# A change to a kernel

A Trainium2 kernel in raw Bass. Each change is traced through the code before it is run; then its result is given, and at the end why.

## The inputs

From the reference program:

~~~python
D_MODEL = 1024
BATCH = 1
SEQ = 128
DEPTH = 1
DEC_BATCH = 1
DEC_SEQ = 512
PAST_LEN = 256
GRID_W = 64
D_CONV = 512
CONV_K = 31
D_MLSTM = 512
N_HEADS = 4
HEAD_DIM = D_MLSTM // N_HEADS
CHUNK = 64
N_GROUPS = 4
EXPERTS_PER_GROUP = 4
N_EXPERTS = N_GROUPS * EXPERTS_PER_GROUP
TOP_K_IN_GROUP = 2
D_EXPERT = 256
N_ADA = 6
EPS = 1e-6
N_IN = 2 * D_CONV + 4 * D_MLSTM + 4 * N_HEADS + 2 * D_MODEL
kernel_name = 'hybrid_conv_mlstm_hmoe_diffusion_step'
_drawn_inputs = setup_inputs
def setup_inputs(seed: int = 0) -> dict:
    key = jax.random.key(seed)
    ks = jax.random.split(key, 32)
    nrm = lambda k, shape, s: jax.random.normal(k, shape, jnp.float32) * s
    D = D_MODEL
    f_bias = jnp.linspace(3.0, 6.0, N_HEADS, dtype=jnp.float32)
    gate_sel = jnp.array([0.0, 1.0], jnp.float32)[None, None, :, None]
    b_gates = nrm(ks[12], (DEPTH, 2, 2, N_HEADS), 0.1) + gate_sel * f_bias
    return {
        'x_prompt': nrm(ks[0], (BATCH, SEQ, D), 1.0),
        'x_sample': nrm(ks[1], (DEC_BATCH, DEC_SEQ, D), 1.0),
        'state_C': nrm(ks[2], (DEC_BATCH, DEPTH, 2, N_HEADS, HEAD_DIM, HEAD_DIM), 0.3),
        'state_n': nrm(ks[3], (DEC_BATCH, DEPTH, 2, N_HEADS, HEAD_DIM), 0.3),
        'state_m': nrm(ks[4], (DEC_BATCH, DEPTH, 2, N_HEADS), 0.5),
        'c': nrm(ks[5], (DEC_BATCH, D), 1.0),
        'c_ctx': nrm(ks[6], (D,), 1.0),
        'norm1_g': 1.0 + nrm(ks[7], (DEPTH, D), 0.05),
        'w_ada': nrm(ks[8], (DEPTH, D, N_ADA * D), 0.5 * D ** -0.5),
        'b_ada': nrm(ks[9], (DEPTH, N_ADA * D), 0.02),
        'w_in': nrm(ks[10], (DEPTH, D, N_IN), D ** -0.5),
        'b_in': nrm(ks[11], (DEPTH, N_IN), 0.02),
        'b_gates': b_gates,
        'w_dw': nrm(ks[13], (DEPTH, CONV_K, D_CONV), CONV_K ** -0.5),
        'b_dw': nrm(ks[14], (DEPTH, D_CONV), 0.02),
        'conv_ln_g': 1.0 + nrm(ks[15], (DEPTH, D_CONV), 0.05),
        'conv_ln_b': nrm(ks[16], (DEPTH, D_CONV), 0.02),
        'w_conv_out': nrm(ks[17], (DEPTH, D_CONV, D), D_CONV ** -0.5),
        'mlstm_hn_g': 1.0 + nrm(ks[18], (DEPTH, D_MLSTM), 0.05),
        'w_mlstm_out': nrm(ks[19], (DEPTH, D_MLSTM, D), D_MLSTM ** -0.5),
        'w_o': nrm(ks[20], (DEPTH, D, D), D ** -0.5),
        'norm2_g': 1.0 + nrm(ks[21], (DEPTH, D), 0.05),
        'w_rg': nrm(ks[22], (DEPTH, D, N_GROUPS), D ** -0.5),
        'b_rg': nrm(ks[23], (DEPTH, N_GROUPS), 0.01),
        'w_re': nrm(ks[24], (DEPTH, D, N_EXPERTS), D ** -0.5),
        'b_re': nrm(ks[25], (DEPTH, N_EXPERTS), 0.01),
        'w_e_gate': nrm(ks[26], (DEPTH, N_EXPERTS, D, D_EXPERT), D ** -0.5),
        'w_e_up': nrm(ks[27], (DEPTH, N_EXPERTS, D, D_EXPERT), D ** -0.5),
        'w_e_down': nrm(ks[28], (DEPTH, N_EXPERTS, D_EXPERT, D), D_EXPERT ** -0.5),
        'norm_final_g': 1.0 + nrm(ks[29], (D,), 0.05),
    }
def setup_inputs(seed=0):
    import zlib
    import numpy as np
    out = dict(_drawn_inputs(seed))
    spreads = {}
    factors = {'state_C': 8.0,
     'state_n': 8.0,
     'state_m': 8.0,
     'b_dw': 8.0,
     'conv_ln_g': 6.649,
     'conv_ln_b': 7.014,
     'mlstm_hn_g': 8.0,
     'norm2_g': 2.88,
     'b_rg': 8.0,
     'b_re': 7.197}
    for name, (base, spread) in spreads.items():
        noise = np.random.default_rng([zlib.crc32(name.encode()), seed]).standard_normal(out[name].shape)
        drawn = base * np.exp(spread * noise) if base else spread * noise
        out[name] = __import__('jax').numpy.asarray(drawn.astype(out[name].dtype))
    for name, factor in factors.items():
        out[name] = (out[name] * factor).astype(out[name].dtype)
    return out
~~~

## The kernel

This version passes the check below. Parts that the changes do not touch are left out, as marked.

~~~python
from contextlib import ExitStack
import concourse.bass as bass
from concourse import mybir
P = 128
D = 1024
KT = D // P
TP, TL = 128, 512
T = TP + TL
NT = T // P
HALF = T // 2
H, HD = 4, 128
DI = H * HD
CT = DI // P
CK = 31
PADW = CK // 2
GW = 64
ROWS = TL // GW
PITCH = GW + PADW
U0 = PADW
U1 = PADW + TP + PADW
UW = U1 + ROWS * PITCH
YW = UW - 2 * PADW
NE, GE, NG = 16, 4, 4
DE = 256
CAP = P
OVER = 9
HEAD = 10
TAPS_LATE = HEAD + 3
PSUM_TAPS = (CK, CK, CK, CK - TAPS_LATE)
NB = NE + OVER
NS = NB + NB % 2
LATE = 2
# ... lines 33 to 38 stand in the diff
POOL_LOOP_AT = 11
SP_LOOP_AT = 15
THREE_UNTIL = POOL_LOOP_AT
FEWER = 2
ZERO_ROW = NS * CAP
LAST_BANK = (2, 0, 6, 4, 2)
CH = 2048
RING = 4
NGRP, GRP = 4, 32
NRAW_ADA = 8
NADA = 12
MP = 96
EPS = 1e-6
QS = HD ** -0.5
NEG = -1e30
ROUND = 1.5 * 2 ** 23
F32, F32R, BF16, I32 = mybir.dt.float32, mybir.dt.float32r, mybir.dt.bfloat16, mybir.dt.int32
ALU = mybir.AluOpType
ACT = mybir.ActivationFunctionType
AX = mybir.AxisListType.X
MUL, ADD, SUB, MAX, MIN = ALU.mult, ALU.add, ALU.subtract, ALU.max, ALU.min
V_CTX, V_C, V_G1, V_BSH, V_BSC, V_BA, V_BGA, V_BQ, V_BK, V_BV, V_BO, V_BMA, V_BMB, V_BDW, V_LG, V_LB, V_HN, NV = (
    0, 8, 16, 24, 32, 40, 44, 48, 52, 56, 60, 64, 72, 80, 84, 88, 92, 96)
C_A, C_GA, C_Q, C_K, C_V, C_O, C_IF = 0, 512, 1024, 1536, 2048, 2560, 3072
C_MA, C_MB = C_IF + 16, C_IF + 16 + D
def units():
    u = [("mod", n) for n in range(NRAW_ADA)]
    ada = iter(range(8, 8 + NADA))
    def z(kind, n, with_ada=True):
        for i in range(n):
            u.append((kind, i))
            if with_ada and kind not in ("gmb",) or (with_ada and i < 2):
                k = next(ada, None)
                if k is not None:
# ... lines 73 to 79 left out
    for i in range(4):
        u.append(("gmb", i))
        k = next(ada, None)
        if k is not None:
# ... lines 84 to 126 left out
def build(nc, a, out):
# ... lines 128 to 137 left out
    ident = keep("ident", [P, P])
    identb = keep("identb", [P, P], BF16)
    ones = keep("ones", [P, P])
# ... lines 141 to 152 left out
    rms = keep("rms", [P, 32])
    bqs = keep("bqs", [P, CT])
    lgs = keep("lgs", [P, CT])
    K = 1024
    spans = []
    def place(name, at, shape, dt=F32):
        with ExitStack() as s:
            if at:
                s.enter_context(nc.sbuf_tensor(f"gap_{name}", [P, int(at)], mybir.dt.uint8))
            t = s.enter_context(nc.sbuf_tensor(name, shape, dt))
        return t
# ... lines 164 to 254 left out
    tokcol = place("tokcol", R0 + 4 * K + 576, [P, 1])
    down_h = place("down_h", 20 * K, [P, 2, CH], F32R)
    down_l = [place("down_l0", 130 * K, [P, CH], F32R), place("down_l1", 36 * K, [P, CH], F32R),
              place("down_l2", 60 * K, [P, CH], F32R)]
    down_raw = [place("down_raw0", 130 * K, [P, CH]), place("down_raw1", 36 * K, [P, CH]),
                place("down_raw2", 60 * K, [P, CH])]
    third_l = place("third_l", 44 * K, [P, 2, CH], F32R)
    third_raw = place("third_raw", 44 * K, [P, 2, CH])
    xh = place("xh", 68 * K, [P, 2, KT, P], F32R)
    xl = place("xl", 76 * K, [P, 2, KT, P], F32R)
    xg = place("xg", 84 * K, [P, 2, D])
    yy = place("yy", 92 * K, [P, 2, D])
    sil = place("sil", CV0, [P, DE])
    act_ = place("act", CV0 + K, [P, DE])
    slot_b = place("slot_b", CV0 + 4 * K, [P, 2], I32)
    ah = place("ah", CV0 + 2 * K, [P, 2, P], F32R)
    al = place("al", CV0 + 3 * K, [P, 2, P], F32R)
    tick = place("tick", CV0 + 4 * K + 64, [P, 3], I32)
    bg2 = place("bg2", R0 + 5 * K, [P, 2, D])
    g2row = place("g2row", 76 * K, [P, D])
    g2bias = place("g2bias", R0 + 5 * K, [2, D])
    gfb = place("gfb", R0 + 13 * K, [P, D])
    ysum = place("ysum", 44 * K, [P, NT, D])
    yx = place("yx", 186 * K, [P, NT - APART, D])
    onehot = [place("onehot0", 64 * K, [P, NT, P], F32R), place("onehot1", 125 * K + 256, [P, NT, P], F32R)]
    tokf = place("tokf", R0 + 3 * K + 256, [P, LATE])
    tokrel = place("tokrel", R0 + 3 * K + 288, [P, LATE, NT])
# ... lines 282 to 287 stand in the diff
    rexp = [plane(0, NG), plane(1, 1)]
    psum = top.enter_context(nc.psum_tensor("psum", [P, 8, 512], F32))
    flat = psum[:, :, :].rearrange("p b n -> p (b n)")
    x_in = [sem(f"x_in{i}") for i in range(NT)]
    vec_in, gw_in, late_in = sem("vec_in"), sem("gw_in"), sem("late_in")
    c_in, lo_early = sem("c_in"), sem("lo_early")
    more_in = [sem(f"more_in{i}") for i in range(RING)]
    state_in = [sem(f"state_in{i}") for i in range(2)]
    raw_in = [sem(f"raw_in{i}") for i in range(RING)]
    gate2_unit_in = [x_in[n] for n in range(4)]
    consts = sem("consts")
    down_in = [*(sem(f"down_in{i}") for i in range(2)), more_in[2]]
    hi_done = sem("hi_done")
    lo_done = sem("lo_done")
    hi_part, lo_part, lo_late = sem("hi_part"), sem("lo_part"), sem("lo_late")
    h_free = sem("h_free")
    z_done = sem("z_done")
    z_free = sem("z_free")
    act_step = sem("act_step")
    dve_step = sem("dve_step")
    pe_start, cols_done = sem("pe_start"), sem("cols_done")
    x_ss, x_inv, x_rstd, x_scaled = sem("x_ss"), sem("x_inv"), sem("x_rstd"), sem("x_scaled")
    xt_turned, xt_free = sem("xt_turned"), sem("xt_free")
    zeroed, cs_done, pick_done = sem("zeroed"), sem("cs_done"), sem("pick_done")
    gate_in, wg_hi, wg_lo = sem("gate_in"), sem("wg_hi"), sem("wg_lo")
    tiny_done, mods_in = sem("tiny_done"), sem("mods_in")
    mod_st = sem("mod_st")
# ... lines 315 to 331 left out
    o_done = sem("o_done")
    conv_step, ln_pe, ln_cent, ln_sq, ln_inv, ln_rstd, ln_norm, ln_y = (
        sem(n) for n in ("conv_step", "ln_pe", "ln_cent", "ln_sq", "ln_inv", "ln_rstd", "ln_norm", "ln_y"))
    sga_done = sem("sga_done")
    b_hi, b_lo = sem("b_hi"), sem("b_lo")
    ab_done, ab_free = sem("ab_done"), sem("ab_free")
    m_sum, m_hi, m_lo = sem("m_sum"), sem("m_hi"), sem("m_lo")
    mrow_in, mrow_done, mod2_st = sem("mrow_in"), sem("mrow_done"), sem("mod2_st")
    mod_in, gate2_in = sem("mod_in"), sem("gate2_in")
    lgt_pe, lgt_done = sem("lgt_pe"), sem("lgt_done")
    x2_in, x2_done = sem("x2_in"), sem("x2_done")
    wo_done, wo_free = sem("wo_done"), sem("wo_free")
    h2_ss, h2_inv, h2_rstd, h2_dve, h2_pe, h2_ev, lg_done = (
        sem(n) for n in ("h2_ss", "h2_inv", "h2_rstd", "h2_dve", "h2_pe", "h2_ev", "lg_done"))
    h2_st = sem("h2_st")
    rt_x, rt_exp, rt_pe = sem("rt_x"), sem("rt_exp"), sem("rt_pe")
    picked, hots, slots, tables = sem("picked"), sem("hots"), sem("slots"), sem("tables")
    e_hi, e_lo, d_hi, d_lo, e_used = (sem(n) for n in ("e_hi", "e_lo", "d_hi", "d_lo", "e_used"))
    slot_set = sem("slot_set")
    xg_in = [sem(f"xg_in{i}") for i in range(2)]
    xt_done, x_hi, x_lo = sem("xt_done"), sem("x_hi"), sem("x_lo")
    gu_done, sil_done, act_done, at_done, a_hi, a_lo = (
        sem(n) for n in ("gu_done", "sil_done", "act_done", "at_done", "a_hi", "a_lo"))
    y_act, y_dve = sem("y_act"), sem("y_dve")
    y_st = [sem(f"y_st{i}") for i in range(2)]
    yg_in = [sem(f"yg_in{i}") for i in range(NT)]
# ... lines 358 to 363 stand in the diff
             (V_LB, a["conv_ln_b"][0]), (V_HN, a["mlstm_hn_g"][0])]
    def wsrc(kind, i):
        if kind == "mod":
            block, half = divmod(i, 2)
            c = D * (block % 2) + 512 * (block // 2)
            return a["w_ada"][0, 512 * half:512 * half + 512, c:c + 512].rearrange("(k p) n -> p k n", p=P)
        if kind == "ada":
            return a["w_ada"][0, :, i * 256:(i + 1) * 256].rearrange("(k p) n -> p k n", p=P)
        if kind in WCOL:
            c = WCOL[kind] + i * 256
            return a["w_in"][0, :, c:c + 256].rearrange("(k p) n -> p k n", p=P)
        if kind in ("wc", "wm"):
            w = a["w_conv_out" if kind == "wc" else "w_mlstm_out"]
            return w[0, :, i * 512:(i + 1) * 512].rearrange("(k p) n -> p k n", p=P)
        return a["w_o"][0, :, i * 256:(i + 1) * 256].rearrange("(k p) n -> p k n", p=P)
    def chunk(t, slot, rows):
        return t[:, slot, :].rearrange("p (k n) -> p k n", k=rows)
    def lat(plane, width):
        return conv[:, plane, width:width + ROWS * PITCH].rearrange("p (r w) -> p r w", w=PITCH)[:, :, 0:GW]
    def ab_bank(n):
        return 2 * ((len(TILES) + n) % 2)
    def wo_bank(n):
        return (ab_bank(14) + n) % 4
    def head_psum(h):
        at = (6, 4)[h % 2] * 512
        return flat[:, at:at + T]
# ... lines 390 to 412 left out
    def with_high(pe, dst, terms):
        for k, (lh, ll, rh) in enumerate(terms):
            pe.matmul(dst, lh, rh, start=(k == 0), stop=False)
            pe.matmul(dst, ll, rh, start=False, stop=False)
    def with_low(pe, dst, terms):
        for k, (lh, rl) in enumerate(terms):
            mm = pe.matmul(dst, lh, rl, start=False, stop=(k == len(terms) - 1))
        return mm
    def load_mod(eng, j, dst, landed):
        for v in range(2):
            eng.dma_start(dst[:, v, :], mod2_d[v:v + 1, j * D:(j + 1) * D].to_broadcast([P, D])).then_inc(landed, 16)
    def h2_out(act, t):
        if t >= 2:
            act.wait_ge(lgt_pe, t - 1)
        for q in range(2):
            act.wait_ge(h2_pe, 2 * t + q + 1)
            act.activation(h2t[:, t % 2, 4 * q:4 * q + 4, :],
                           psum[:, 5 + q, :].rearrange("p (k n) -> p k n", k=4), ACT.Copy).then_inc(h2_ev, 1)
    def logits_out(act, t):
        act.wait_ge(lgt_pe, t + 1)
        act.activation(lgt[:, t, :], psum[:, 4, 0:P], ACT.Copy).then_inc(lgt_done, 1)
    def routing(dve, then):
# ... lines 435 to 470 left out
        then(dve.tensor_tensor_scan(incl, ones[:, 0:NE], ov, 0.0, MUL, ADD))
# ... lines 472 to 495 left out
        dve.tensor_scalar(slot_i[:, :], r1[:, 17, 0:NS], float(EMPTY * P), None, ADD).then_inc(slots, 1)
# ... lines 497 to 552 left out
    def experts_pool(pool):
        pool.wait_ge(picked, 2)
        pool.tensor_tensor(ob[:, :, :, 1, :], obh[:, :, :, :], toff[:, :, :].unsqueeze(1).to_broadcast([P, 2, NT, NS]),
                           MUL).then_inc(consts, 1)
        pool.wait_ge(h2_st, 16 * (NT + 1))
        pool.wait_ge(slots, 1)
# ... lines 559 to 574 left out
            gather(s, slot_b[:, s:s + 1])
        def low(s, b):
            pool.wait_ge(d_hi, b + 1)
            n = buffer(b, s)
            pool.tensor_tensor(down_l[n][:, :], down_raw[n][:, :], down_h[:, s, :].bitcast(F32), SUB).then_inc(d_lo, 1)
        for b in range(3):
            known_gather(b)
        for b in range(POOL_LOOP_AT):
            known_gather(b + 3)
            low(b % 2, b)
        pairs = pair_count(pool)
        with pool.Fori(POOL_LOOP_AT // 2, pairs - 2) as p:
            for b, s, _ in pair_slots(p):
                counted_gather(1 - s, b + 3)
                low(s, b)
        counted_gather(0, 2 * pairs)
        low(1, 2 * pairs - 3)
        low(0, 2 * pairs - 2)
        low(1, 2 * pairs - 1)
        pool.wait_ge(y_st[0], 16 * (pairs + FILL))
        pool.wait_ge(y_st[1], 16 * (pairs - 1 + FILL))
        pool.wait_ge(xt_done, 4 * pairs + 2)
        carry(2, row_i[:, 0, 0:1])
        def rows_back(t, i, dst):
            pool.indirect_dma_start(out=dst, out_offset=None, in_=y_d,
                                    in_offset=bass.IndirectOffsetOnAxis(ap=row_i[:, t, i:i + 1], axis=0),
                                    bounds_check=ZERO_ROW).then_inc(yg_in[t], 16)
# ... lines 602 to 607 stand in the diff
        def gate_inputs():
            sp.wait_ge(consts, 14)
            sp.dma_start(y_d[ZERO_ROW:ZERO_ROW + 1, :].rearrange("o (a b) -> o a b", b=P // 2),
                         mask[0:1, 0, :].bitcast(F32).unsqueeze(1).to_broadcast([1, 2 * D // P, P // 2])).then_inc(h2_st, 16)
            for d in range(2):
                for f in range(2):
                    rows = slice(32 * d, 32 * d + H)
                    c = C_IF + 8 * d + 4 * f
                    sp.dma_start(gbias[rows, 2 * f:2 * f + 1], a["b_in"][0, c:c + H].rearrange("(h o) -> h o", o=1)).then_inc(gate_in, 16)
                    sp.dma_start(gbias[rows, 2 * f + 1:2 * f + 2], a["b_gates"][0, d, f].rearrange("(h o) -> h o", o=1)).then_inc(gate_in, 16)
                sp.dma_start(m0[rows, :], a["state_m"][0, 0, d].rearrange("(h o) -> h o", o=1)).then_inc(gate_in, 16)
        def late_rows():
            sp.wait_ge(mrow_done, 1)
            sp.dma_start(mod2_d.rearrange("v (p c) -> p v c", p=MP), mrow[0:MP, :, :]).then_inc(mod2_st, 16)
            sp.wait_ge(mod2_st, 16)
            sp.wait_ge(b_lo, 8)
            sp.dma_start(g2bias[:, :], a["b_ada"][0:1, 5 * D:6 * D].to_broadcast([2, D])).then_inc(mod2_st, 16)
            for j, dst in enumerate((bg1, bsh, bsc)):
                load_mod(sp, j, dst, mod_in)
            sp.wait_ge(zeroed, 2)
            sp.dma_start(wr[:, :, 0:NG], a["w_rg"][0].rearrange("(p k) n -> p k n", p=P)).then_inc(late_in, 16)
            sp.dma_start(wr[:, :, NG:20], a["w_re"][0].rearrange("(p k) n -> p k n", p=P)).then_inc(late_in, 16)
            sp.dma_start(rb[:, 0:NG], a["b_rg"][0:1, :].to_broadcast([P, NG])).then_inc(late_in, 16)
            sp.dma_start(rb[:, NG:20], a["b_re"][0:1, :].to_broadcast([P, NE])).then_inc(late_in, 16)
        for t in range(NT):
            src = a["x_prompt"][0] if t == 0 else a["x_sample"][0, (t - 1) * P:t * P, :]
            sp.dma_start(x5[:, t, :], src).then_inc(x_in[t], 16)
# ... lines 635 to 657 left out
        def gate_up(b, s, pick):
            n = buffer(b, s)
            for c, name in enumerate(("w_e_gate", "w_e_up")):
# ... lines 661 to 667 left out
                dst, landed = (third_raw[:, c, :], more_in[c]) if n == 2 else (w_raw[:, 2 * n + c, :], raw_in[2 * n + c])
                sp.dma_start(dst.rearrange("p (k n) -> p k n", k=KT), pick(a[name], "(p k) n -> p k n")).then_inc(landed, 16)
# ... lines 670 to 687 left out
            sp.dma_start(chunk(w_more, n, KT), wsrc("ada", NRAW_ADA + NADA + n)).then_inc(gate2_unit_in[n], 16)
        gate2_unit(0)
        gate2_unit(1)
        gate_up(0, 0, own(0))
        for t in range(3):
            h2_store(t)
        gate2_unit(2)
        gate2_unit(3)
        gate_up(1, 1, own(1))
        for t in range(3, NT):
            h2_store(t)
        gate_up(2, 0, own(2))
        sp.wait_ge(x2_done, NT)
        down_weights(1, 1, own(1))
        sp.wait_ge(lg_done, 1)
        down_weights(0, 0, own(0))
        sp.wait_ge(h2_st, 16 * (NT + 1))
        down_weights(2, 0, own(2))
        gate_up(3, 1, own(3))
        for b in range(4, SP_LOOP_AT):
            gate_up(b, b % 2, own(b))
            down_weights(b - 1, 1 - b % 2, own(b - 1))
        pairs = pair_count(sp)
        with sp.Fori(SP_LOOP_AT // 2, pairs) as p:
            for b, s, _ in pair_slots(p):
                gate_up(b, s, by_table(b))
                down_weights(b - 1, 1 - s, by_table(b - 1))
        down_weights(2 * pairs, 0, by_table(2 * pairs))
        for t in range(NT):
# ... lines 717 to 723 stand in the diff
    def _(pool):
        def diagonal(t):
            pool.affine_select(out=t[:, :], in_=t[:, :], compare_op=ALU.not_equal, fill=1.0, base=0,
                               pattern=[[-1, P]], channel_multiplier=1).then_inc(consts, 1)
        pool.memset(ident[:, :], 0.0).then_inc(consts, 1)
        pool.wait_ge(consts, 1)
        diagonal(ident)
        pool.memset(gbias[:, :], 0.0).then_inc(consts, 1)
        pool.memset(m0[:, :], 0.0).then_inc(consts, 1)
        pool.memset(wgh[:, :, :].bitcast(F32), 0.0).then_inc(consts, 1)
        pool.memset(wgl[:, :, :].bitcast(F32), 0.0).then_inc(consts, 1)
        pool.memset(ones[:, :], 1.0).then_inc(consts, 1)
        pool.memset(onesb[:, :], 1.0).then_inc(consts, 1)
        pool.memset(identb[:, :], 0.0).then_inc(consts, 1)
        pool.memset(mask[:, :, :], 0.0).then_inc(consts, 1)
        pool.memset(conv[:, :, :], 0.0).then_inc(consts, 1)
        pool.wait_ge(consts, 11)
        diagonal(identb)
        pool.affine_select(out=mask[:, 0, :], in_=mask[:, 0, :], compare_op=ALU.is_ge, fill=NEG, base=0,
                           pattern=[[1, P]], channel_multiplier=-1).then_inc(consts, 1)
        pool.affine_select(out=mask[:, 1, :], in_=mask[:, 1, :], compare_op=ALU.is_ge, fill=NEG, base=0,
                           pattern=[[-1, P]], channel_multiplier=1).then_inc(consts, 1)
        for g in range(NRAW_ADA, LOW_BY_DVE[0]):
            if g == UNIT_AT["v", 0] - 1:
                pool.wait_ge(h_lo, KT)
                pool.memset(gz[0:64, 5, :], 1.0).then_inc(consts, 1)
                pool.wait_ge(consts, 15)
                pool.memset(gz[0:32, 5, 0:T:P], 0.0).then_inc(consts, 1)
                pool.memset(gz[32:64, 5, P - 1:T:P], 0.0).then_inc(consts, 1)
                pool.wait_ge(consts, 17)
# ... lines 754 to 760 left out
    def _(pe):
        def turn(dst, src, n=P):
            return pe.transpose(dst, src, ident[0:n, 0:n])
        pe.wait_ge(consts, 2)
# ... lines 765 to 819 left out
        def first_high(k):
# ... lines 821 to 825 left out
            for j, tile in enumerate(FIRST):
                w = w_h[:, NRAW_ADA % RING, k * 256 + j * P:k * 256 + (j + 1) * P]
                for r in (hh, hl):
                    for q in range(2):
                        pe.matmul(psum[:, bank_of(tile) + q, 0:HALF], w, r[:, k, q * HALF:(q + 1) * HALF],
                                  start=(k == 0 and r is hh), stop=False)
# ... lines 832 to 837 left out
        def first_units():
            pe.wait_ge(consts, 8)
# ... lines 840 to 853 left out
            pe.wait_ge(consts, 12)
# ... lines 855 to 887 left out
        def gates_turn():
# ... lines 889 to 896 left out
            for ci, (h, d) in enumerate(CHAINS):
                col = 64 + 32 * d + h
                mm = pe.matmul(psum[:, 7, ci * NT:(ci + 1) * NT], ident[64:128, col:col + 1].to_broadcast([64, P]),
# ... lines 900 to 956 left out
        def channel_sums(n):
# ... lines 958 to 962 left out
            for q in range(2):
                mm = pe.matmul(psum[:, 4 + q, 0:YW // 2], ones[:, :], lnr[:, q * (YW // 2):(q + 1) * (YW // 2)],
# ... lines 965 to 1092 left out
        def gate2_products(n):
# ... lines 1094 to 1100 left out
            mm = pe.matmul(psum[0:GRP, n // 2, (n % 2) * 256:(n % 2 + 1) * 256], ident[0:2, 0:GRP],
# ... lines 1102 to 1117 left out
        for n in range(2 * NT):
            if n == 0:
                pe.wait_ge(consts, 18)
# ... lines 1121 to 1171 left out
                mm = pe.matmul(psum[:, 2 - 2 * v + q, :], pick[:, v:v + 1].to_broadcast([P, P]), g2row[:, q * 512:(q + 1) * 512],
                               start=True, stop=True)
            mm.then_inc(z_done, 1)
        keep_clock(4, 3)
        pe.wait_ge(z_free, len(TILES) + 4)
        turn_x(0, 0, 0)
        pe.wait_ge(hots, 2)
        for n in range(2 * NT):
            mm = pe.matmul(psum[:, 6, 4 * NS:7 * NS], oa[:, n // NT, n % NT, :], obw[:, :, n, :],
                           start=(n == 0), stop=(n == 2 * NT - 1))
        mm.then_inc(rt_pe, 1)
        for b in range(LOOP_AT):
            slot(b, b % 2, b // 2, b == 0)
        pairs = pair_count(pe)
        with pe.Fori(LOOP_AT // 2, pairs - 1) as p:
            for one in pair_slots(p):
                slot(*one)
        slot(*pair_slots(pairs - 1)[0])
        slot(*pair_slots(pairs - 1)[1], last=True)
        def add_rows(t, late, q, start=False, stop=False):
            cols = slice(q * 512, (q + 1) * 512)
            for rows in (y_hi, y_lo):
                mm = pe.matmul(psum[:, LAST_BANK[t] + q, :], onehot[late][:, t, :], rows[late][:, cols],
                               start=(start and rows is y_hi), stop=(stop and rows is y_lo))
            return mm
        def add_gathered(t, stop):
# ... lines 1198 to 1209 stand in the diff
        pe.wait_ge(y_dve, 2 * pairs + 1)
        for q in range(2):
            add_rows(0, 0, q, start=True)
        down(0, 2 * pairs, last=True)
        for q in range(2):
            add_rows(1, 0, q, start=True)
        for t in range(NT):
            if t == 4:
                pe.wait_ge(f_gated, 1)
            if t > 1:
                for q in range(2):
                    add_rows(t, 0, q, start=True)
            if t == 0:
                add_gathered(t, False)
            for q in range(2):
                if t == 0:
                    pe.wait_ge(y_dve, 2 * pairs + 2 + q)
                mm = add_rows(t, 1, q, stop=(t == 0))
            if t:
                mm = add_gathered(t, True)
            mm.then_inc(f_both, 1)
    @block.scalar
    def _(act):
        def raw_hi(g):
            raw_landed(act, g)
            if NRAW_ADA < g < NRAW_ADA + RING:
                chunk_used(act, g - RING - 1)
            act.activation(w_h[:, g % RING, :], w_raw[:, g % RING, :], ACT.Copy).then_inc(hi_done, 1)
# ... lines 1238 to 1248 left out
        for t in range(BY_ACT):
            act.wait_ge(x_in[t], 16)
            act.activation(junk[:, t, :], x5[:, t, :], ACT.Square, accum_out=rms[:, t:t + 1]).then_inc(x_ss, 1)
        act.wait_ge(consts, 7)
        act.activation(rms[:, 31:32], ones[:, 0:1], ACT.Sqrt)
        act.wait_ge(x_inv, 1)
        act.activation(rms[:, 8:8 + NT], rms[:, 8:8 + NT], ACT.Sqrt).then_inc(x_rstd, 1)
        def gate_weights():
            act.wait_ge(consts, 6)
            act.wait_ge(gw_in, 16)
            for d in range(2):
                for f in range(2):
                    act.activation(wgh[:, :, 64 * f + 32 * d:64 * f + 32 * d + H],
                                   wgr[:, :, 8 * d + 4 * f:8 * d + 4 * f + H], ACT.Copy).then_inc(wg_hi, 1)
        def input_turned(t):
            for q in range(2):
                n = 2 * t + q
                act.wait_ge(xt_turned, n + 1)
                act.activation(xt[:, 4 * q:4 * q + 4, t * P:(t + 1) * P],
                               psum[:, 2 + n % 2, :].rearrange("p (k n) -> p k n", k=4), ACT.Copy).then_inc(xt_free, 1)
# ... lines 1269 to 1274 left out
        def turned(kind, h):
# ... lines 1276 to 1278 left out
            dst = vtok[:, h, :, 0:HD] if kind == "v" else ktok[:, h, :, :]
            act.activation(dst, src, ACT.Copy).then_inc(turn_free, 1)
        def gates():
            act.wait_ge(gate_abs, 1)
            act.activation(gz[0:64, 2, :], gz[0:64, 2, :], ACT.Exp, scale=-1.0).then_inc(act_step, 1)
            act.wait_ge(act_step, 1)
            act.activation(gz[0:64, 2, :], gz[0:64, 2, :], ACT.Ln, bias=1.0).then_inc(gate_ln, 1)
        def gates2():
# ... lines 1287 to 1291 left out
            act.activation(gz[0:64, 3, :], gz[0:64, 3, :], ACT.Exp, scale=-1.0).then_inc(gate_rows, 1)
# ... lines 1293 to 1298 left out
        def high_part(g, part):
            cols = slice(part * (CH // 2), (part + 1) * (CH // 2))
            raw_landed(act, g)
            act.activation(w_h[:, g % RING, cols], w_raw[:, g % RING, cols],
                           ACT.Copy).then_inc(hi_done if part else hi_part, 1)
        def state_share(ci, i):
# ... lines 1305 to 1308 left out
            act.activation(inter[:, :], psum[:, 7, 0:HD + 1], ACT.Copy,
                           scale=tokg[:, 1, c, col:col + 1]).then_inc(t_done, 1)
# ... lines 1311 to 1315 left out
        def chain(ci):
# ... lines 1317 to 1333 left out
            if d == 0:
# ... lines 1335 to 1337 left out
                act.activation(st[:, :], flat[:, 6 * 512:6 * 512 + T], ACT.Copy).then_inc(st_free, 1)
# ... lines 1339 to 1351 left out
        def evacuate(tile, kind, i):
# ... lines 1353 to 1368 left out
            if (kind, i) == ("gmb", 7):
                act.wait_ge(ln_y, CT)
                act.wait_ge(o_done, H)
                for c in range(CT):
                    act.wait_ge(h_free, c + 1)
                    act.activation(hh[:, c, 0:TP], conv[:, accp(c), 0:TP], ACT.Copy)
                    act.activation(hh[:, c, TP:T].rearrange("p (r w) -> p r w", w=GW), lat(accp(c), U1 - U0), ACT.Copy).then_inc(b_hi, 1)
                for h in range(H):
# ... lines 1377 to 1380 left out
                    act.activation(hh[:, CT + h, :], hmt[:, h, :], ACT.Copy).then_inc(b_hi, 1)
            act.wait_ge(z_done, tile + 1)
            bias = lambda base: vcol[:, base + i:base + i + 1]
            def z(dst, func, base, **more):
                act.activation(halves(dst), pair(tile), func, bias=bias(base), **more).then_inc(z_free, 1)
            if kind == "ada":
                if i > NRAW_ADA:
                    act.wait_ge(mod_st, 32 * (i - NRAW_ADA))
                act.activation(modrow[:, :], psum[:, bank_of(tile), 0:256], ACT.Copy).then_inc(z_free, 1)
# ... lines 1390 to 1395 left out
            elif kind == "gate":
# ... lines 1397 to 1401 left out
                act.activation(vtok[:, :, :, HD], ones[:, 0:H * NT].rearrange("p (h t) -> p h t", h=H), ACT.Copy)
# ... lines 1403 to 1413 left out
            elif kind == "q":
                act.wait_ge(u_done, CT)
                act.activation(halves(qt[:, i, :]), pair(tile), ACT.Identity, bias=bqs[:, i:i + 1],
                               scale=QS).then_inc(z_free, 1)
# ... lines 1418 to 1421 left out
            elif kind == "o":
# ... lines 1423 to 1425 left out
                for h in ((), (0, 1), (2, 3), ())[i]:
                    act.wait_ge(hn_pe, h + 1)
                    act.activation(hmt[:, h, :], head_psum(h), ACT.Copy,
                                   scale=vcol[:, V_HN + h:V_HN + h + 1]).then_inc(hmt_done, 1)
                if i == 3:
                    act.activation(sga[:, :, :], sga[:, :, :], ACT.Sigmoid).then_inc(sga_done, 1)
            elif kind == "gmb":
# ... lines 1433 to 1440 left out
                if i == 3:
                    act.wait_ge(ln_inv, 1)
                    act.activation(lnr[:, :], lnr[:, :], ACT.Sqrt).then_inc(ln_rstd, 1)
                    for c in range(CT):
                        act.wait_ge(ln_norm, c + 1)
                        act.activation(conv[:, accp(c), 0:YW], conv[:, accp(c), 0:YW], ACT.Silu,
                                       bias=vcol[:, V_LB + c:V_LB + c + 1], scale=vcol[:, V_LG + c:V_LG + c + 1]).then_inc(ln_y, 1)
        def mod_out(block):
# ... lines 1449 to 1451 left out
            act.activation(modrow8[:, :], psum[:, block % 2, :], ACT.Copy).then_inc(z_free, 1)
        def mod_cols(block):
            act.wait_ge(tiny_done, block + 1)
            act.activation(mods[:, block, :], psum[:, block % 2, 0:8], ACT.Copy).then_inc(mods_in, 1)
        def first_half(part):
            cols = slice(part * (CH // 2), (part + 1) * (CH // 2))
            raw_landed(act, NRAW_ADA)
            chunk_used(act, 0)
            act.activation(w_h[:, NRAW_ADA % RING, cols], w_raw[:, NRAW_ADA % RING, cols],
                           ACT.Copy).then_inc(hi_done if part else hi_part, 1)
        def input_high(k):
            act.wait_ge(h_mod, k + 1)
            act.activation(hh[:, k, :], xt[:, k, :], ACT.Copy).then_inc(h_hi, 1)
# ... lines 1465 to 1489 left out
        for g, (kind, i) in enumerate(UNITS):
# ... lines 1491 to 1493 left out
            if (kind, i) == ("o", 0):
                act.wait_ge(hn_inv, 1)
                act.activation(hrs[:, 1, :], hrs[:, 1, :], ACT.Sqrt).then_inc(hn_rstd, 1)
# ... lines 1497 to 1504 left out
            if kind == "wc":
                for m in range(4 * i, 4 * i + 4):
                    act.wait_ge(m_sum, m + 1)
                    act.activation(mh[:, m, :], mrg[:, m % 2, 0, :], ACT.Copy).then_inc(m_hi, 1)
# ... lines 1509 to 1513 left out
        def w_hi(s, b, u, c):
            n = buffer(b, s)
            landed = 16 * loads(b, s, u)
            if c == 2:
                act.wait_ge(down_in[n], landed + 16 * (n == 2))
                act.activation(down_h[:, s, :], down_raw[n][:, :], ACT.Copy).then_inc(d_hi, 1)
            else:
# ... lines 1521 to 1524 left out
                act.activation(w_h[:, 2 * s + c, :], raw_of(b, s, c), ACT.Copy).then_inc(e_hi, 1)
        for t in range(NT):
            act.wait_ge(x2_done, t + 1)
            act.activation(hsqr[:, :], x2[:, t, :], ACT.Square, accum_out=rms[:, 16 + t:17 + t]).then_inc(h2_ss, 1)
            act.wait_ge(h2_inv, t + 1)
            act.activation(rms[:, 24 + t:25 + t], rms[:, 24 + t:25 + t], ACT.Sqrt).then_inc(h2_rstd, 1)
# ... lines 1531 to 1539 left out
        act.dma_start(gfb[:, :], a["norm_final_g"].rearrange("(o n) -> o n", o=1).to_broadcast([P, D])).then_inc(gate2_in, 16)
        def gate2_rows(n):
            act.wait_ge(z_done, len(TILES) + 2 * n + 2)
            act.activation(g2row[:, n * 512:(n + 1) * 512], psum[:, n, :], ACT.Copy).then_inc(z_free, 1)
# ... lines 1544 to 1551 left out
        for v in range(2):
            act.wait_ge(z_done, len(TILES) + 5 + v)
            act.activation(bg2[:, v, :].rearrange("p (q n) -> p q n", q=2), psum[:, 2 - 2 * v:4 - 2 * v, :],
                           ACT.Copy).then_inc(z_free, 1)
        def x_high(s, b, q, first=False):
# ... lines 1557 to 1559 left out
            act.activation(xh[:, s, 4 * q:4 * q + 4, :], psum[:, 2 + q, :].rearrange("p (k n) -> p k n", k=4),
                           ACT.Copy).then_inc(x_hi, 1)
        def a_high(b, first=False):
# ... lines 1563 to 1565 left out
            act.activation(ah[:, :, :], psum[:, 4, 0:DE].rearrange("p (j n) -> p j n", j=2), ACT.Copy).then_inc(a_hi, 1)
        def y_left(s, j, b, first=False):
# ... lines 1568 to 1570 left out
            act.activation(yy[:, s, 0:512], psum[:, 5, :], ACT.Copy).then_inc(y_act, 1)
        def late_high(late, b):
            act.wait_ge(e_used, b + 1)
            for q in range(2):
                act.activation(y_hi[late][:, q * 512:(q + 1) * 512], psum[:, 5 + q, :], ACT.Copy).then_inc(y_act, 1)
# ... lines 1576 to 1583 left out
            early = b if isinstance(b, int) else 2
            if early > 0:
                a_high(b - 1, early == 1)
            if not last:
                for q in range(2):
                    x_high(1 - s, b + 1, q, early == 0)
            if early >= 2:
                store_y(s, b - 2)
            if not last:
                for c in range(2):
                    w_hi(1 - s, b + 1, u + s, c)
            act.wait_ge(gu_done, b + 1)
            if early > 0:
                act.wait_ge(act_done, b)
            act.activation(sil[:, :], psum[:, s, 0:DE], ACT.Silu).then_inc(sil_done, 1)
            w_hi(s, b, u, 2)
            if last:
                late_high(0, b - 1)
            elif early > 0:
                y_left(1 - s, u - 1 + s, b - 1, early == 1)
        for b in range(LOOP_AT):
            slot(b, b % 2, b // 2)
        pairs = pair_count(act)
        with act.Fori(LOOP_AT // 2, pairs - 1) as p:
            for one in pair_slots(p):
                slot(*one)
        slot(*pair_slots(pairs - 1)[0])
# ... lines 1611 to 1621 stand in the diff
            act.wait_ge(state_st[ci % 2], states_out(ci))
    @block.vector
    def _(dve):
        steps = [0]
        def then(ins):
            steps[0] += 1
            ins.then_inc(dve_step, 1)
            dve.wait_ge(dve_step, steps[0])
        dve.memset(cs[:, :, :], 0.0).then_inc(zeroed, 1)
        dve.wait_ge(consts, 2)
        dve.tensor_reduce(pick[:, :], ident[:, :].rearrange("p (j v) -> p v j", j=NGRP), AX, ADD).then_inc(pick_done, 1)
        for t in range(BY_ACT, NT):
            dve.wait_ge(x_in[t], 16)
            then(dve.scalar_tensor_tensor(out=junk[:, t, :], in0=x5[:, t, :], scalar=1.0, in1=x5[:, t, :], op0=MUL, op1=MUL,
                                          accum_out=rms[:, t:t + 1]))
        dve.wait_ge(x_ss, BY_ACT)
        then(dve.tensor_scalar(rms[:, 8:8 + NT], rms[:, 0:NT], 1.0 / D, EPS, MUL, ADD))
        dve.reciprocal(rms[:, 8:8 + NT], rms[:, 8:8 + NT]).then_inc(x_inv, 1)
        dve.wait_ge(x_rstd, 1)
        for t in range(NT):
            dve.tensor_scalar(x5[:, t, :], x5[:, t, :], rms[:, 8 + t:9 + t], None, MUL).then_inc(x_scaled, 1)
        dve.wait_ge(pe_start, 2)
        dve.tensor_copy(vcol[:, :], psum[:, 6, 128:128 + NV])
        dve.tensor_copy(taps[:, :], psum[:, 6, 256:256 + CK * CT]).then_inc(cols_done, 1)
        dve.wait_ge(cols_done, 1)
        dve.tensor_scalar(bqs[:, :], vcol[:, V_BQ:V_BQ + CT], QS, None, MUL)
        def early_low(n):
            g = EARLY_LOW[n]
# ... lines 1650 to 1682 left out
        for d in range(2):
            for f in range(2):
                dst = slice(64 * f + 32 * d, 64 * f + 32 * d + H)
                dve.tensor_tensor(wgl[:, :, dst], wgr[:, :, 8 * d + 4 * f:8 * d + 4 * f + H],
                                  wgh[:, :, dst].bitcast(F32), SUB).then_inc(wg_lo, 1)
# ... lines 1688 to 1716 left out
        dve.wait_ge(consts, 11)
# ... lines 1718 to 1734 left out
        dve.wait_ge(consts, 17)
# ... lines 1736 to 1739 left out
        for dirn in (fwd, bwd):
            dve.tensor_tensor_scan(dirn(2, 0, T), dirn(5, 0, T), dirn(1, 0, T), 0.0, MUL, ADD)
            dve.tensor_tensor_scan(dirn(3, 0, TP), dirn(1, 0, TP), dirn(0, 0, TP), 0.0, ADD, MAX)
            start = m0[0:32, :] if dirn is fwd else m0[32:64, :]
# ... lines 1744 to 1747 left out
        dve.tensor_tensor(stacked[:, :], ident[:, 0:64], ident[:, 64:P], ADD)
# ... lines 1749 to 1787 left out
        def low_part(j, part):
            g = LOW_BY_DVE[j]
            cols = slice(part * (CH // LOW_PARTS), (part + 1) * (CH // LOW_PARTS))
            if part < LOW_PARTS // 2:
# ... lines 1792 to 1799 left out
        for n in range(NSTEP):
# ... lines 1801 to 1806 left out
            if ci % 2:
                for part in ((), (), (0, 1), (2,), (3,))[i]:
                    low_part(ci // 2, part)
# ... lines 1810 to 1929 left out
        then(dve.tensor_tensor_scan(iota[:, :], ones[:, :], ones[:, :], -1.0, MUL, ADD))
        then(dve.tensor_tensor(tmp[:, 0, 0:P], ident[:, :], iota[:, :], MUL))
# ... lines 1932 to 1951 left out
        for t in range(NT):
# ... lines 1953 to 1955 left out
            then(dve.tensor_scalar(rms[:, 24 + t:25 + t], rms[:, 16 + t:17 + t], 1.0 / D, EPS, MUL, ADD))
            dve.reciprocal(rms[:, 24 + t:25 + t], rms[:, 24 + t:25 + t]).then_inc(h2_inv, 1)
            dve.wait_ge(h2_rstd, t + 1)
            then(dve.scalar_tensor_tensor(out=h2[:, t, :], in0=x2[:, t, :], scalar=rms[:, 24 + t:25 + t],
# ... lines 1960 to 2026 left out
                w_lo(1 - s, b + 1, 1)
            if last:
                late_low_rows(0, b - 1, b)
            elif early > 0:
                y_right(1 - s, u - 1 + s, b - 1, early == 1)
        for b in range(LOOP_AT):
            slot(b, b % 2, b // 2)
        pairs = pair_count(dve)
        with dve.Fori(LOOP_AT // 2, pairs - 1) as p:
            for one in pair_slots(p):
                slot(*one)
        slot(*pair_slots(pairs - 1)[0])
        slot(*pair_slots(pairs - 1)[1], last=True)
        a_low(2 * pairs)
        dve.wait_ge(d_hi, 2 * pairs + 1)
        dve.tensor_tensor(down_l[0][:, :], down_raw[0][:, :], down_h[:, 0, :].bitcast(F32), SUB).then_inc(d_lo, 1)
        def gathered_sum(t):
            dve.wait_ge(yg_in[t], 32)
            second = xg[:, t, :] if t < APART else yx[:, t - APART, :]
            dve.tensor_tensor(ysum[:, t, :], ysum[:, t, :], second, ADD).then_inc(hots, 1)
        gathered_sum(0)
        late_low_rows(1, 2 * pairs, 2 * pairs + 2)
        gathered_sum(1)
        dve.wait_ge(gate2_in, 16)
        dve.wait_ge(z_free, len(TILES) + 4)
        def last_norm(t):
            dve.wait_ge(f_rstd, t + 1)
            width = D if t < NT - 1 else D // 2
            for c in range(0, D, width):
                dve.scalar_tensor_tensor(out=yo[:, t, c:c + width], in0=yo[:, t, c:c + width], scalar=rms[:, 8 + t:9 + t],
                                         in1=gfb[:, c:c + width], op0=MUL, op1=MUL).then_inc(f_out, 1)
        for t in range(NT + 1):
            if t == 2:
                gathered_sum(3)
            if t < NT:
                dve.wait_ge(f_both, t + 1)
                dve.tensor_tensor(yo[:, t, :], flat[:, LAST_BANK[t] * 512:LAST_BANK[t] * 512 + D], bg2[:, min(t, 1), :], MUL).then_inc(f_gated, 1)
            if t:
                dve.wait_ge(f_ss, t)
                then(dve.tensor_scalar(rms[:, 7 + t:8 + t], rms[:, t - 1:t], 1.0 / D, EPS, MUL, ADD))
                dve.reciprocal(rms[:, 7 + t:8 + t], rms[:, 7 + t:8 + t]).then_inc(f_inv, 1)
# ... lines 2068 to 2074 stand in the diff
        "b_gates", "w_dw", "b_dw", "conv_ln_g", "conv_ln_b", "w_conv_out", "mlstm_hn_g", "w_mlstm_out", "w_o", "norm2_g",
        "w_rg", "b_rg", "w_re", "b_re", "w_e_gate", "w_e_up", "w_e_down", "norm_final_g"]
_OUTS = [("y_prompt", (1, TP, D)), ("y_sample", (1, TL, D)), ("new_C", (1, 1, 2, H, HD, HD)), ("new_n", (1, 1, 2, H, HD)),
         ("new_m", (1, 1, 2, H))]
def kernel(**inputs):
    import numpy as np
    import concourse.bacc as bacc
    from concourse.bass_utils import run_bass_kernel_spmd
    nc = bacc.Bacc("TRN2", target_bir_lowering=False, num_devices=1)
    arrays, a, out = {}, {}, {}
    for name in _INS:
        x = np.ascontiguousarray(inputs[name])
        arrays[f"in_{name}"] = x
        a[name] = nc.dram_tensor(f"in_{name}", x.shape, mybir.dt.from_np(x.dtype), kind="ExternalInput").ap()
    for name, shape in _OUTS:
        out[name] = nc.dram_tensor(f"out_{name}", shape, F32, kind="ExternalOutput").ap()
    build(nc, a, out)
    r = run_bass_kernel_spmd(nc, [arrays], core_ids=[0])
    return tuple(r.results[0][f"out_{name}"] for name, _ in _OUTS)
~~~

## The check

Each version is built for the chip and then run in the instruction-level simulator with its race detector on. The run must end, and the outputs must be finite and agree with the reference within bounds. A version can fail by a data race, a semaphore race, a deadlock, NaN or inf, wrong values, a read of memory that it has not written, or a refusal by the build. The simulator fills memory that was never written with NaN and refuses most reads of bytes that still belong to an earlier tile.

## Change 1, to the kernel above

~~~diff
--- before.py
+++ after.py
@@ -33,6 +33,8 @@
 FILL_AT = NE - LATE
 APART = 2
 SUMMED = {0: 4, 1: 5, 3: 6}
+POOL_SUMMED = {2: 1, 4: 2}
+SCALED_BY_ACT = 3
 FILL = (NS - FILL_AT) // 2
 EMPTY = 16
 LOOP_AT = 13
@@ -282,6 +284,7 @@
     y_of = lambda t, s: t[:, s, :, :].rearrange("p k n -> p (k n)")
     y_hi, y_lo = [y_of(xh, 1), y_of(xh, 0)], [y_of(xl, 1), y_of(xl, 0)]
     yo = place("yo", 138 * K, [P, NT, D])
+    yg = place("yg", 158 * K, [P, SCALED_BY_ACT, D])
     fsq = place("fsq", 84 * K, [P, D])
     hsqr = place("hsqr", 76 * K, [P, D])
     plane = lambda n, w: r1[:, n, 0:NT * w].rearrange("p (t w) -> p t w", w=w)
@@ -358,6 +361,8 @@
     f_both, f_gated, f_sum, f_ss, f_inv, f_rstd, f_out = (
         sem(n) for n in ("f_both", "f_gated", "f_sum", "f_ss", "f_inv", "f_rstd", "f_out"))
     f_st = sem("f_st")
+    pool_sum, POOL_SUM = consts, 18
+    f_gain, F_GAIN = slots, 1
     VROWS = [(V_CTX, a["c_ctx"]), (V_C, a["c"][0]), (V_G1, a["norm1_g"][0]),
              (V_BSH, a["b_ada"][0, 0:2 * D]), (V_BA, a["b_in"][0, C_A:C_Q]), (V_BQ, a["b_in"][0, C_Q:C_IF]),
              (V_BMA, a["b_in"][0, C_MA:C_MB + D]), (V_BDW, a["b_dw"][0]), (V_LG, a["conv_ln_g"][0]),
@@ -602,6 +607,18 @@
         for t in range(NT):
             rows_back(t, 0, ysum[:, t, :])
             rows_back(t, 1, xg[:, t, :] if t < APART else yx[:, t - APART, :])
+        def rows_summed(t):
+            pool.wait_ge(yg_in[t], 32)
+            pool.tensor_tensor(ysum[:, t, :], ysum[:, t, :], yx[:, t - APART, :], ADD).then_inc(pool_sum, 1)
+        def final_gain(t):
+            pool.wait_ge(f_sum, t + 1)
+            pool.tensor_tensor(yg[:, t, :], yo[:, t, :], gfb[:, :], MUL).then_inc(f_gain, 1)
+        rows_summed(2)
+        pool.wait_ge(gate2_in, 16)
+        final_gain(0)
+        rows_summed(4)
+        for t in range(1, SCALED_BY_ACT):
+            final_gain(t)
     block = top.enter_context(nc.Block())
     @block.sync
     def _(sp):
@@ -717,7 +734,7 @@
             sp.wait_ge(f_out, t + 1)
             dst = out["y_prompt"][0] if t == 0 else out["y_sample"][0, (t - 1) * P:t * P, :]
             if t < NT - 1:
-                sp.dma_start(dst, yo[:, t, :]).then_inc(f_st, 16)
+                sp.dma_start(dst, (yg if t < SCALED_BY_ACT else yo)[:, t, :]).then_inc(f_st, 16)
         sp.dma_start(dst[:, 0:D // 2], yo[:, NT - 1, 0:D // 2]).then_inc(f_st, 16)
         sp.wait_ge(f_st, 16 * (NT + 1))
     @block.gpsimd
@@ -1198,12 +1215,10 @@
             if t in SUMMED:
                 pe.wait_ge(hots, SUMMED[t])
             else:
-                pe.wait_ge(yg_in[t], 32)
-            parts = (ysum[:, t, :],) if t in SUMMED else (ysum[:, t, :], yx[:, t - APART, :])
+                pe.wait_ge(pool_sum, POOL_SUM + POOL_SUMMED[t])
             for q in range(2):
-                for part in parts:
-                    mm = pe.matmul(psum[:, LAST_BANK[t] + q, :], ident[:, :], part[:, q * 512:(q + 1) * 512],
-                                   start=False, stop=(stop and part is parts[-1]))
+                mm = pe.matmul(psum[:, LAST_BANK[t] + q, :], ident[:, :], ysum[:, t, q * 512:(q + 1) * 512],
+                               start=False, stop=stop)
             return mm
         turn_act(2 * pairs)
         pe.wait_ge(hots, 3)
@@ -1611,11 +1626,18 @@
         slot(*pair_slots(pairs - 1)[1], last=True)
         a_high(2 * pairs)
         late_high(1, 2 * pairs)
+        act.activation(rms[:, 31:32], ones[:, 0:1], ACT.Sqrt)
+        def final_scale(t):
+            act.wait_ge(f_gain, F_GAIN + t + 1)
+            act.wait_ge(f_rstd, t + 1)
+            act.activation(yg[:, t, :], yg[:, t, :], ACT.Copy, scale=rms[:, 8 + t:9 + t]).then_inc(f_out, 1)
         for t in range(NT):
             act.wait_ge(f_sum, t + 1)
             act.activation(fsq[:, :], yo[:, t, :], ACT.Square, accum_out=rms[:, t:t + 1]).then_inc(f_ss, 1)
             act.wait_ge(f_inv, t + 1)
             act.activation(rms[:, 8 + t:9 + t], rms[:, 8 + t:9 + t], ACT.Sqrt).then_inc(f_rstd, 1)
+            if 1 <= t <= SCALED_BY_ACT:
+                final_scale(t - 1)
         act.wait_ge(f_out, NT + 1)
         act.dma_start(out["y_sample"][0, (NT - 2) * P:(NT - 1) * P, D // 2:D], yo[:, NT - 1, D // 2:D]).then_inc(f_st, 16)
         for ci in (len(CHAINS) - 2, len(CHAINS) - 1):
@@ -2068,7 +2090,7 @@
             if t < NT:
                 dve.wait_ge(f_gated, t + 1)
                 dve.tensor_tensor(yo[:, t, :], yo[:, t, :], x2[:, t, :], ADD).then_inc(f_sum, 1)
-            if t:
+            if t > SCALED_BY_ACT:
                 last_norm(t - 1)
     top.close()
 _INS = ["x_prompt", "x_sample", "state_C", "state_n", "state_m", "c", "c_ctx", "norm1_g", "w_ada", "b_ada", "w_in", "b_in",
~~~

### Trace

1. The diff in order, with what each hunk touches.
- Constants: POOL_SUMMED = {2: 1, 4: 2}, SCALED_BY_ACT = 3.
- `yg` placed at 158 K, [P, 3, 1024] fp32, 12 KiB per partition.
- Semaphore aliases: `pool_sum` is `consts` with base 18; `f_gain` is `slots` with base 1.
- Pool tail: `rows_summed(2)`, wait `gate2_in`, `final_gain(0)`, `rows_summed(4)`, `final_gain(1)`, `final_gain(2)`.
- SP: output rows t < 3 leave from `yg`, row 3 from `yo`.
- PE: tiles 2 and 4 wait `pool_sum` and add one `ysum` part instead of two parts.
- ACT: a Sqrt on rms column 31, then `final_scale(t-1)` for t = 1..3, which increments `f_out`.
- DVE: `last_norm(t - 1)` only where t > 3, so rows 3 and 4.

2. Does `consts` stand at 18 before the pool sums? Printed increments: ident memset 1, diagonal 2, gbias 3, m0 4, wgh 5, wgl 6, ones 7, onesb 8, identb 9, mask 10, conv 11, then diagonal and two selects 14, gz 15, two more 17, and `ob` 18. `rows_summed(2)` gives 19 and `rows_summed(4)` gives 20. PE waits 18 + 1 and 18 + 2. All come from Pool, and the two sums are separated by `final_gain(0)`'s wait on `f_sum`. The counts match.

3. Does `slots` stand at 1? The printed DVE increment is `slot_i ... .then_inc(slots, 1)`, and Pool waits `slots, 1` near the start of `experts_pool`, so its own later increments come after that one. `final_gain(0..2)` raise it to 2, 3, 4, and ACT waits `F_GAIN + t + 1` = 2, 3, 4. Other users of `slots`, if any, are in lines left out; nothing printed conflicts.

4. Does the Pool order deadlock? `rows_summed(2)` needs only `yg_in[2]` at 32. `final_gain(0)` needs `f_sum` 1, which DVE gives at t = 0 after `f_both` 1, and PE's t = 0 work waits `hots` 4, not Pool. PE t = 2 needs 19, already available. `rows_summed(4)` follows `f_sum` 1, long before PE t = 4 needs it. PE t = 3 waits `hots` 6, from `gathered_sum(3)` at the head of DVE's t = 2; DVE's t = 1 needs `f_ss` 1 from ACT t = 0, which has no `final_scale`. ACT t = 1 waits `f_gain` 2, t = 2 waits 3, t = 3 waits 4, and these need `f_sum` 1, 2, 3, all given by DVE before the matching `f_ss`. No cycle appears.

5. Are the operands ready and legal? Pool reads SBUF only (`ysum`, `yx`, `yo`, `gfb`), and the Trainium skill's GPSIMD page bars only PSUM. `gfb` is covered by `gate2_in` 16, its DMA's increment. `yo[:, t]` is complete at `f_sum` t + 1, and for t < 3 no one writes it afterwards: DVE's in-place norm is gone, and ACT's Square only reads. `yg` is written by Pool before ACT's in-place scale, ordered by `f_gain`; `rms[:, 8 + t]` is ordered by `f_rstd`. What else has lived at 158–170 K stands in lines left out; `yo` ends at 158 K and `yx` starts at 186 K.

6. Arithmetic: y · gain first, then · rstd; the same product up to rounding. PE sums one pre-added part; `stop` moves to that matmul. For t = 2 and 4 the group still starts in `add_rows(t, 0, q, start=True)`. The values hold.

7. Now `f_out`, which formerly only DVE raised, in row order. New increments: ACT rows 0, 1, 2 (three), DVE row 3 (one), DVE row 4 halves (two). The total is 6 = NT + 1, so ACT's `act.wait_ge(f_out, NT + 1)` is met only by all of them. Does each SP wait identify its row? SP does `sp.wait_ge(f_out, t + 1)` and for t = 2 sends `yg[:, 2, :]` at value 3.

8. Run ACT at t = 3: Square of row 3, wait `f_inv` 4, Sqrt with `.then_inc(f_rstd, 1)` making 4, and only then `final_scale(2)`, which also waits `f_gain` 4, then runs its activation over 1024 elements and increments `f_out`. Run DVE at t = 4: gate row 4, `f_ss` 4, `f_inv` 4, `f_sum` 5, then `last_norm(3)`: `dve.wait_ge(f_rstd, 4)`, the multiply, `f_out` + 1.

9. Does anything place `last_norm(3)` after `final_scale(2)`? Its waits in DVE's t = 4 are `f_both` 5, `f_ss` 4, DVE's own `dve_step`, `f_gated` 5 and `f_rstd` 4. The ACT ones are raised by instructions ahead of `final_scale(2)` in ACT's queue. `f_both` 5 comes from PE, which waits `f_gated`, `hots` and `pool_sum` 20, none of them after `final_scale(2)`. So the two are unordered. If DVE finishes first, `f_out` goes 2 → 3 by row 3's increment, SP's wait for 3 passes, and the DMA reads `yg[:, 2]` while ACT is rewriting it. The 00-overview page of the Trainium skill says engines run in parallel and synchronize only through semaphores; here the semaphore does not name the writer.

10. Are the other values exact? Value 1 can come only from row 0: row 3 needs `f_rstd` 4, raised after `final_scale(1)` was issued in ACT's t = 2. Whether `final_scale(1)` has completed by `f_rstd` 4 follows from ACT's strict FIFO with the intervening Square, Sqrt and waits. Value 4: row 4's increments need `f_rstd` 5, raised after `final_scale(2)` in ACT's queue, so rows 0–3 make up the first four. The fault is at value 3 alone.

11. How likely is the wrong order in time? After giving `f_inv` 4 DVE still has the add of row 4 before `last_norm(3)`, while ACT does a short Sqrt and the scale, so the usual run probably gives the right bytes. The detector judges order rather than luck: the wait at 3 can be met by ACT's or by DVE's increment.

12. Weighing: semaphore bases, Pool order, operands and arithmetic close. The fault is the shared `f_out` with two unordered incrementers, ACT row 2 and DVE row 3, met by `sp.wait_ge(f_out, 3)`. Its consequence is an unordered DMA read of `yg[:, 2]`, but the ambiguous wait is the first thing a detector should name, so a semaphore race is forecast above a data race.

Verdict before the run: it fails with a semaphore race (chance of passing: 7 in 100).

### Result

The version failed with a semaphore race.

~~~text
SemaphoreRace: SP (I-460) waits for semaphore $253 f_out >= 3, which can be met by Activation (I-7022) (incremented it to 3) and also by DVE (I-8706) (incremented it to 4): on hardware the wait may pass after either.
~~~

## Trying a fix

Step 9 found this fault: SP (I-460) waits for `f_out` 3; Activation (I-7022), raising it to 3, is `final_scale(2)`, and DVE (I-8706), raising it to 4, is `last_norm(3)`. One DVE wait must put the second increment after the first.

~~~diff
--- before.py
+++ after.py
@@ -2091,4 +2091,6 @@
                 dve.wait_ge(f_gated, t + 1)
                 dve.tensor_tensor(yo[:, t, :], yo[:, t, :], x2[:, t, :], ADD).then_inc(f_sum, 1)
+            if t == SCALED_BY_ACT + 1:
+                dve.wait_ge(f_out, SCALED_BY_ACT)
             if t > SCALED_BY_ACT:
                 last_norm(t - 1)
~~~

DVE's first `f_out` increment now follows all three of ACT's, so the SP waits for 1, 2 and 3 name ACT's rows, and 4 and 5 name DVE's. No cycle arises: `final_scale(2)` needs `f_gain` 4 and `f_rstd` 3, and the Sqrt ahead of it needs `f_inv` 4, which DVE gives before the new wait. No count changes. The remaining risk is a hidden overlap of `yg` at 158 K with an unprinted tile. Chance of passing: 86 in 100.

The patched version passed the check.

The run confirms that one DVE wait for `f_out` 3 removes the ambiguity, and the check raised no fault from a hidden overlap at 158 K; the patched version was not run on a chip. It cures the fault. It gives up the freedom of `last_norm(3)` to overlap ACT's scale of row 2, though the two share no data. Placing `final_scale(t - 1)` ahead of ACT's Sqrt would be another place, untried.

## Why change 1 failed

Where every increment is 1, a wait for at least a count names its writers only if each increment that it does not count is ordered after the wait or after the counted increments. The overview page of the Trainium skill states that engines synchronize only through semaphores. Before the change every printed `f_out` increment came from `last_norm`, on one engine in row order.

On a chip, if DVE came first, SP would send `yg[:, 2, :]` before ACT had scaled it (not run).

The trace in hindsight. The trace's forecast was right, by the right cause. Steps 8 and 9 decided it: `f_rstd` 4 is raised ahead of `final_scale(2)`, and nothing DVE waits on up to `last_norm(3)` comes after that scale.

Recounted: `f_out` total 3 + 1 + 2 = 6; `consts` 18, 19, 20; `slots` 1 to 4; `yo` at 138 K with 5 rows of 4 KiB ends at 158 K. Step 3 left other users of `slots`, and step 5 earlier tenants of 158 to 170 K, to lines left out. The patched version keeps both unchanged, and the check raised nothing there. Step 11's timing is a guess.

To carry over. When some increments of a counted semaphore move to another engine, check for every wait value that each increment which the wait does not count is ordered after the wait or after the increments that it counts, or give each engine its own semaphore.
